# A change to a kernel

A Trainium2 kernel in Tile. Each change is traced through the code before it is run; then its result is given, and at the end why.

## The inputs

From the reference program:

~~~python
D_MODEL = 1024
BATCH = 1
SEQ = 256
DEPTH = 2
CHUNK = 64
N_META = 16
N_A_LAYERS = DEPTH // 2
N_B_LAYERS = DEPTH - N_A_LAYERS
D_RNN = 3 * D_MODEL // 2
N_LRU_BLOCKS = 16
LRU_BLOCK = D_RNN // N_LRU_BLOCKS
LRU_C = 8.0
CONV_A_WIDTH = 4
N_FOX_HEADS = 16
FOX_HEAD_DIM = D_MODEL // N_FOX_HEADS
Q_BLOCK = 128
D_FF = ((8 * D_MODEL // 3 + 255) // 256) * 256
CONV_F_WIDTH = 3
DN_ALPHA = (2 * DEPTH) ** 0.25
DN_BETA = (8 * DEPTH) ** -0.25
LN_EPS = 1e-5
D_FF_2 = 2752
HEAD_DIM = 64
HEAD_SLOTS = 16
NUM_BUCKETS = 32
T5_MAX_EXACT = 16
T5_MAX_DIST = 128
GATHER_Q_BLOCK = 32
RMS_EPS = 1e-6
NEG_INF = -1e30
MLA_HEADS = 8
MLA_NOPE = 64
MLA_ROPE = 32
MLA_V = 64
MLA_Q_LORA = 256
MLA_KV_LORA = 128
ROPE_THETA = 10000.0
NSA_HEADS = 8
NSA_GROUPS = 2
NSA_HPG = NSA_HEADS // NSA_GROUPS
NSA_CMP_LEN = 32
NSA_CMP_STRIDE = 16
NSA_CMP_HID = 256
NSA_SLC_BLOCK = 64
NSA_SLC_TOP = 8
NSA_WINDOW = 512
NSA_FORCED = 1e6
DIL_PAIRS = ((128, 1), (512, 4), (2048, 16))
DIL_HPG = 4
def setup_inputs(seed=0):
    out = dict(first_inputs(seed))
    for name, value in second_inputs(seed + 1).items():
        if name != "x":
            out[name + "_2"] = value
    return out
def setup_inputs(seed=0):
    import zlib
    import numpy as np
    out = dict(_drawn_inputs(seed))
    spreads = {}
    factors = {'a_conv_b': 2.803,
     'a_b_r': 8.0,
     'a_b_i': 8.0,
     'kv_f_b': 3.04,
     'f_conv_b': 6.01,
     'mla_q_norm_g_2': 8.0,
     'mla_kv_norm_g_2': 4.787,
     'mla_qk_g_2': 8.0,
     'nsa_cmp_pe_2': 3.775,
     'nsa_qk_g_2': 8.0,
     'dil_qk_g_2': 8.0,
     'moba_qk_g_2': 8.0}
    for name, (base, spread) in spreads.items():
        noise = np.random.default_rng([zlib.crc32(name.encode()), seed]).standard_normal(out[name].shape)
        drawn = base * np.exp(spread * noise) if base else spread * noise
        out[name] = jnp.asarray(drawn.astype(out[name].dtype))
    for name, factor in factors.items():
        out[name] = (out[name] * factor).astype(out[name].dtype)
    return out
~~~

## The kernel

This version passes the check below. Parts that the changes do not touch are left out, as marked.

~~~python
import math
import concourse.bass as bass
import concourse.tile as tile
from concourse import mybir
F32 = mybir.dt.float32
F32R = mybir.dt.float32r
AF = mybir.ActivationFunctionType
OP = mybir.AluOpType
AX = mybir.AxisListType
PSUM = bass.MemoryType.PSUM
DRAM = bass.MemoryType.DRAM
D = 1024
KC = 8
S = 256
NM = 16
L = S + NM
DR = 1536
DF1 = 2816
DF2 = 2752
ALPHA = math.sqrt(2.0)
NEG = -1e30
class Kernel:
    def __init__(self, tc, a, out, dbg=None):
        self.tc, self.nc, self.a, self.out, self.dbg = tc, tc.nc, a, out, dbg
    def tile(self, shape, tag, dt=F32, bufs=None):
        self.n = getattr(self, "n", 0) + 1
        kw = {} if bufs is None else {"bufs": bufs}
        return self.sb.tile(list(shape), dt, tag=tag, name=f"{tag}_{self.n}", **kw)
    def psum(self, tag="s"):
        self.n = getattr(self, "n", 0) + 1
        return self.pp.tile([128, 512], F32, tag=tag, name=f"p{tag}_{self.n}")
    def big(self, i, shape, dt=F32):
        return self.tile(shape, f"B{i}", dt)
    def split(self, hi, lo, src, hi_eng="act", lo_eng="dve"):
        nc = self.nc
        if hi_eng == "act":
            nc.scalar.copy(hi, src)
        else:
            nc.vector.tensor_copy(hi, src)
        (nc.vector if lo_eng == "dve" else nc.gpsimd).tensor_sub(lo, src, hi)
    def mm3(self, ps, wh, wl, xh, xl, start, stop):
        mm = self.nc.tensor.matmul
        mm(ps, wh, xh, start=start, stop=False)
        mm(ps, wh, xl, start=False, stop=False)
        mm(ps, wl, xh, start=False, stop=stop)
    def raw(self, src, k, w):
        parts = []
        step = min(k, 2048 // w)
        for k0 in range(0, k, step):
            kn = min(step, k - k0)
            t = self.tile([128, kn, w], "raw")
            rows = src[k0 * 128 : (k0 + kn) * 128]
            if len(src.shape) == 2:
                self.nc.sync.dma_start(t, rows.rearrange("(k p) c -> p k c", p=128))
            else:
                n = src.shape[2]
                for g in range(src.shape[1]):
                    self.nc.sync.dma_start(t[:, :, g * n : g * n + n], rows[:, g, :].rearrange("(k p) c -> p k c", p=128))
            parts.append((k0, kn, t))
        return parts
    def wsplit(self, parts, k, c0, w=128):
        hi = self.tile([128, k, w], "wh", F32R)
        lo = self.tile([128, k, w], "wl", F32R)
# ... lines 64 to 70 stand in the diff
                if m % 2 == 0:
                    b = min(256, w - m * 128)
                    parts = self.raw(W[:, c0 + m * 128 : c0 + m * 128 + b], kmax, b)
# ... lines 74 to 84 stand in the diff
        ps = self.psum("g")[:, : T + 2]
        for k in range(KC):
            self.mm3(ps, hi[:, k, :], lo[:, k, :], xh[:, k, :], xl[:, k, :], k == 0, k == KC - 1)
        c = self.tile([128, 2], "ns")
        f = self.tile([128, T], "e")
        nc.vector.tensor_copy(c, ps[:, T : T + 2])
        nc.vector.scalar_tensor_tensor(f, mean, c[:, 0:1], ps[:, :T], op0=OP.mult, op1=OP.subtract)
        nc.vector.tensor_mul(f, f, r)
        nc.scalar.activation(f, f, AF.Identity, bias=c[:, 1:2], scale=-1.0)
        return f
    def gemm_out(self, W, K, xs, epilogue, load=None, mid=None, before=None):
        nk = -(-K // 128)
        groups = [(k0, min(2, nk - k0)) for k0 in range(0, nk, 2)]
        for half in range(2):
            pss = [self.psum("g") for _ in range(4)]
            rawt = {}
            for k0, kn in groups:
                if k0 % 4 == 0:
                    r0, r1 = k0 * 128, min(K, (k0 + 4) * 128)
                    nfull = (r1 - r0) // 128
                    t = self.tile([128, 4, 512], "raw")
                    cs = slice(half * 512, half * 512 + 512)
                    if load:
                        load(t, k0, nfull, cs)
                    elif nfull:
                        self.nc.sync.dma_start(
                            t[:, :nfull, :],
                            W[r0 : r0 + nfull * 128, cs].rearrange("(k p) c -> p k c", p=128),
                        )
                    if r0 + nfull * 128 < r1:
                        self.nc.sync.dma_start(t[: r1 - r0 - nfull * 128, nfull, :], W[r0 + nfull * 128 : r1, cs])
                    rawt = t
                if half == 0 and before:
                    before(k0)
                hi = self.tile([128, kn, 512], "wh", F32R)
                lo = self.tile([128, kn, 512], "wl", F32R)
                rows2 = min(128, K - (k0 + kn - 1) * 128)
                q = k0 % 4
                if rows2 == 128:
                    self.split(hi, lo, rawt[:, q : q + kn, :])
                else:
                    if kn == 2:
                        self.split(hi[:, 0, :], lo[:, 0, :], rawt[:, q, :])
                    self.split(hi[:rows2, kn - 1, :], lo[:rows2, kn - 1, :], rawt[:rows2, q + kn - 1, :])
                last = k0 + kn == nk
                if not last and k0:
                    self.ada(int(K > 2000 and (half, k0) in self.plan["out"]))
                if half == 1 and k0 == 2:
                    if mid:
                        mid()
                for m in range(4):
                    for j in range(kn):
# ... lines 137 to 143 left out
                    if last:
                        epilogue(half * 4 + m, pss[m][:, : xh.shape[-1]])
# ... lines 146 to 155 left out
        ps = self.psum("s")
# ... lines 157 to 160 left out
    def new_x(self, tags=("xh", "xl")):
        self.xh, self.xl = (self.tile([128, KC, L], t, F32R) for t in tags)
    def out_norm(self, W, K, xs, hp, T, gcol, bcol, x0, last=False, early=None, late=None, before=None):
# ... lines 164 to 175 left out
        def ahead(m):
            if early:
                g = gcol[:, m : m + 1]
                nc.scalar.activation(fh[:, m, :T], hp[:, m, :], AF.Copy, scale=g)
                nc.vector.scalar_tensor_tensor(fl[:, m, :T], hp[:, m, :], g, fh[:, m, :T], op0=OP.mult, op1=OP.subtract)
# ... lines 181 to 184 left out
        def add(key, v, eng):
# ... lines 186 to 189 left out
        def epi(m, ps):
# ... lines 191 to 193 left out
            if m < 4:
                nc.vector.scalar_tensor_tensor(hp[:, m, :], x[:, m, :], ALPHA, ps, op0=OP.mult, op1=OP.add)
            else:
# ... lines 197 to 199 left out
                if m < 6:
                    add("S2", q, nc.gpsimd)
                else:
                    st["q", m] = q
        def mid():
# ... lines 205 to 210 left out
            nc.scalar.activation(k, kp, AF.Copy, scale=2.0)
            for c in range(4, 8):
                nc.vector.scalar_tensor_tensor(hp[:, c, :], x[:, c, :], ALPHA, k, op0=OP.mult, op1=OP.subtract)
            for c in range(4):
                nc.gpsimd.tensor_sub(hp[:, c, :], hp[:, c, :], k)
                ahead(c)
                add("S2", square(c), nc.gpsimd)
            st["S1"] = e()
            nc.gpsimd.tensor_add(st["S1"], hp[:, 0, :], hp[:, 1, :])
            add("S1", hp[:, 2, :], nc.gpsimd)
            add("S1", hp[:, 3, :], nc.gpsimd)
        self.gemm_out(W, K, xs, epi, mid=mid, before=before)
# ... lines 223 to 238 left out
        if early:
            self.first = fh, fl, T, mb, r
        if not last:
            self.new_x(*(late or ()))
            xh, xl = (t[:, :, x0 : x0 + T] for t in (self.xh, self.xl))
        for c0 in range(0, KC, 2):
            for c in (c0, c0 + 1):
                nc.vector.tensor_mul(hp[:, c, :], hp[:, c, :], r)
                g, b = gcol[:, c : c + 1], bcol[:, c : c + 1]
                if last:
                    nc.vector.tensor_scalar(x[:, c, :], hp[:, c, :], g, b, op0=OP.mult, op1=OP.add)
# ... lines 250 to 252 left out
                nc.scalar.activation(xh[:, c, :], hp[:, c, :], AF.Identity, bias=b, scale=g)
                nc.vector.tensor_scalar(x[:, c, :], hp[:, c, :], g, b, op0=OP.mult, op1=OP.add)
                nc.vector.tensor_sub(xl[:, c, :], x[:, c, :], xh[:, c, :])
    def warm(self, src):
        t = self.tile([128, 1], "warm")
        self.nc.scalar.activation(t, src[:, 0:1], AF.Abs_reciprocal_sqrt, bias=self.eps_ln, scale=0.0)
    def rsqrt(self, v, eps_col, eps, T, tag="e"):
# ... lines 260 to 262 left out
        nc.scalar.activation(y, v, AF.Abs_reciprocal_sqrt, bias=eps_col, scale=1.0)
        nc.vector.scalar_tensor_tensor(t, v, eps, y, op0=OP.add, op1=OP.mult)
        nc.vector.scalar_tensor_tensor(t, t, -0.5, y, op0=OP.mult, op1=OP.mult)
        nc.vector.scalar_tensor_tensor(y, t, 1.5, y, op0=OP.add, op1=OP.mult)
        return y
    def load_x(self):
# ... lines 269 to 277 left out
        for c in range(KC):
# ... lines 279 to 283 left out
            nc.scalar.copy(self.xh[:, c, :], ps[:, :L])
            nc.vector.tensor_sub(self.xl[:, c, :], ps[:, :L], self.xh[:, c, :])
            nc.scalar.copy(self.x[:, c, :], ps[:, :L])
        self.busy(8)
    def busy(self, n):
        ps = self.psum("s")
        for _ in range(n):
            self.nc.tensor.matmul(ps[:, 0:128], self.onesD, self.onesD, start=True, stop=True)
    def recurrent(self):
# ... lines 293 to 303 left out
        nc.scalar.activation(e, e, AF.Exp, scale=-1.0)
# ... lines 305 to 310 left out
        nc.vector.tensor_scalar(den, lam, -1.0, 0.0, op0=OP.mult, op1=OP.max)
        nc.vector.scalar_tensor_tensor(p, p, 2.0, den, op0=OP.mult, op1=OP.add)
# ... lines 313 to 318 left out
        rec = [self.big(4, [128, 6, L]), self.big(5, [128, 6, L])]
        asum = self.big(2, [128, 6, L])
        tt = self.big(3, [128, 6, L])
        def rec_epi(i, ps):
            m = i - 12
            y = rec[m // 6][:, m % 6, :]
            nc.scalar.activation(y, ps, AF.Identity, bias=cb[:, m : m + 1], scale=cw(3, m))
            for j in (1, 2, 3):
                nc.vector.scalar_tensor_tensor(
                    y[:, j:], ps[:, : L - j], cw(3 - j, m), y[:, j:], op0=OP.mult, op1=OP.add
# ... lines 329 to 331 left out
            if m % 3 == 2 and m > 2:
                gates(m // 3 - 1)
# ... lines 334 to 342 left out
        def gates(sb):
# ... lines 344 to 347 left out
            rhl = self.big(6, [128, 2, 3, L], F32R)
            rh, rl = rhl[:, 0], rhl[:, 1]
            self.split(rh, rl, src)
            for mc_ in range(3):
# ... lines 352 to 355 left out
                for g in range(2):
                    raw = bands[g][:, s2 * 3 + kl[0] : s2 * 3 + kl[0] + nk, mc_ * 128 : mc_ * 128 + 128]
                    self.split(wh[:, g], wl[:, g], raw)
                m = sb * 3 + mc_
                th = []
                for g in range(2):
                    ps = self.psum("s")[:, :L]
                    for j, k in enumerate(kl):
                        self.mm3(ps, wh[:, g, j, :], wl[:, g, j, :], rh[:, k, :], rl[:, k, :], j == 0, j == nk - 1)
                    o = self.tile([128, L], "e")
                    nc.scalar.activation(o, ps, AF.Tanh, bias=(hbr, hbi)[g][:, m : m + 1], scale=0.5)
                    th.append(o)
# ... lines 368 to 371 left out
                nc.scalar.activation(tt[:, mm, :], th[0], AF.Tanh, bias=sp, scale=sp)
                msp = msp2[:, m : m + 1]
                nc.scalar.activation(asum[:, mm, :], th[0], AF.Exp, bias=msp, scale=msp)
                rc = rec[h][:, mm, :]
                nc.vector.scalar_tensor_tensor(rc, th[1], 1.0, rc, op0=OP.add, op1=OP.mult)
                w, t = asum[:, mm, :], tt[:, mm, :]
                nc.vector.scalar_tensor_tensor(w, w, 1.0, t, op0=OP.add, op1=OP.mult)
                nc.vector.scalar_tensor_tensor(t, w, -2.0, w, op0=OP.add, op1=OP.mult)
        def roots():
            nc.scalar.activation(tt, tt, AF.Sqrt, scale=-1.0)
        def lru(m):
            q = rec[m // 6][:, m % 6, :]
            w, t = asum[:, m % 6, :], tt[:, m % 6, :]
            nc.vector.scalar_tensor_tensor(t, t, 0.5, q, op0=OP.mult, op1=OP.mult)
            nc.vector.tensor_scalar(w, w, -1.0, 1.0, op0=OP.mult, op1=OP.add)
            nc.vector.tensor_tensor_scan(q, w, t, 0.0, OP.mult, OP.add)
        W = a["a_w_in"][0]
        blocks = [(0, 128), (128, 128), (256, 256), (512, 512), (1024, 512)]
        self.gemm_in(W, [(DR + c, w) for c, w in blocks], self.xh, self.xl, 0, L, rec_epi)
        g0, g1, g2 = self.big(0, [128, 8, L], F32R), self.big(1, [128, 8, L], F32R), self.big(6, [128, 8, L], F32R)
# ... lines 392 to 395 left out
        after = self.tile([128, 1], "after", bufs=1)
        held = []
        last = [None]
        GG = 1
        def gate_epi(m, ps):
            held.append((m, ps))
            if m < GG:
                return
            if m == GG:
                gates(3)
                roots()
                nc.scalar.activation(after, tt[:, 5, 0:1], AF.Copy, scale=0.0)
            if m > 5:
                lru(m)
            while held:
                m, ps = held.pop(0)
                y = self.tile([128, L], "e")
# ... lines 413 to 415 left out
                self.split(hi, lo, y)
                last[0] = y
        self.gemm_in(W, [(0, 512), (512, 256)], self.xh, self.xl, 0, L, gate_epi)
        def before(k0):
            if 2 <= k0 < 8:
                self.gemm_in(W, [(512 + k0 * 128, 256)], self.xh, self.xl, 0, L, gate_epi, tag="s")
            if k0 == 6:
                self.warm(last[0])
        self.finish_columns()
        ln = self.col_ln
        self.out_norm(
            a["a_w_out"][0], DR, gs, lambda: self.big(2, [128, 8, L]), L, ln[:, 0:8], ln[:, 16:24], 0,
            early=("B4", "B5"), before=before,
        )
    def atanh_series(self, s, shape):
# ... lines 431 to 436 left out
        for d in (13, 11, 9, 7, 5, 3):
            nc.vector.scalar_tensor_tensor(p, p, 1.0 / d, s2, op0=OP.add, op1=OP.mult)
        nc.vector.scalar_tensor_tensor(p, p, 1.0, s, op0=OP.add, op1=OP.mult)
        return p
    def conv_ffn(self, layer):
        nc, a = self.nc, self.a
        cols = self.col_f[layer]
        cw = lambda k, m: cols[k // 2][:, (k % 2) * 44 + m : (k % 2) * 44 + m + 1]
        cb = lambda m: cols[1][:, 44 + m : 45 + m]
        full = layer == 0
        n0, n1 = (0, L) if full else (14, L)
        T = L if full else S
        N = n1 - n0
# ... lines 450 to 455 left out
        W = a["f_w_in"][layer]
        bias = self.t5()
        def conv(m, ps):
            y = self.tile([128, T], "e")
            if full:
                nc.scalar.activation(y, ps, AF.Identity, bias=cb(m), scale=cw(2, m))
                for j in (1, 2):
                    nc.vector.scalar_tensor_tensor(
                        y[:, j:], ps[:, : T - j], cw(2 - j, m), y[:, j:], op0=OP.mult, op1=OP.add
                    )
            else:
                nc.scalar.activation(y, ps[:, 2:], AF.Identity, bias=cb(m), scale=cw(2, m))
                for j in (1, 2):
                    nc.vector.scalar_tensor_tensor(
                        y, ps[:, 2 - j : 2 - j + T], cw(2 - j, m), y, op0=OP.mult, op1=OP.add
                    )
            return y
        for c0 in range(0, DF1, 256):
            w = min(256, DF1 - c0)
            pg = self.raw(W[:, c0 : c0 + w], KC, w)
            pv = self.raw(W[:, DF1 + c0 : DF1 + c0 + w], KC, w)
            for j in range(w // 128):
                ys = []
                for parts, m in ((pg, c0 // 128 + j), (pv, 22 + c0 // 128 + j)):
                    hi, lo = self.wsplit(parts, KC, j * 128)
                    if c0 == 0:
                        ps = self.first_tile(hi, lo)
                    else:
                        ps = self.psum("g")[:, :N]
                        for k in range(KC):
                            self.mm3(ps, hi[:, k, :], lo[:, k, :], self.xh[:, k, n0:n1], self.xl[:, k, n0:n1], k == 0, k == KC - 1)
                    ys.append(conv(m, ps))
                y, v = ys
                nc.scalar.activation(y, y, AF.Gelu_apprx_tanh)
                nc.gpsimd.tensor_mul(y, y, v)
                hi, lo = gs(c0 // 128 + j)
                self.split(hi, lo, y, lo_eng="pool")
            self.ada(int(c0 // 256 in self.plan["conv"]))
            if full and c0 // 256 in (0, 3, 6):
                next(bias, None)
        self.warm(y)
        hp = self.big(6, [128, 8, T])
        ln = self.col_ln[:, 32 + layer * 8 : 56 + layer * 8]
        if not full:
            self.X = self.x[:, :, NM:]
            self.sq = []
            self.ahead(0, 0)
        self.out_norm(a["f_w_out"][layer], DF1, gs, hp, T, ln[:, 0:8], ln[:, 16:24], L - T, not full, *(("xh", "xl"), (("B4", "B5"),)) if full else ())
    def fox(self):
        nc, a = self.nc, self.a
        W = a["kv_w"]
        kT = self.big(0, [128, 8, L])
        qT = self.big(1, [128, 8, 258])
        V = self.big(2, [128, 2, D])
        VX = self.big(3, [128, 2, D])
        vbd, vM = VX[:64, 0, :], VX[:16, 1, :]
        def k_epi(m, ps):
            nc.scalar.copy(kT[:, m, :], ps)
        def v_epi(i, ps):
            m = i - 8
            v = self.tile([128, L], "e")
            nc.scalar.copy(v, ps)
            pt = self.psum("s")
            self.transpose(pt[:, 0:128], v[:, 16:144])
            self.transpose(pt[:, 128:256], v[:, 144:272])
            self.transpose(pt[:16, 256:384], v[:, 0:16])
            ms = slice(m * 128, m * 128 + 128)
            nc.vector.tensor_copy(V[:, :, ms], pt[:, 0:256].rearrange("p (a b) -> p a b", a=2))
            nc.vector.tensor_copy(vM[:, ms], pt[:16, 256:384])
        def q_epi(m, ps):
            nc.scalar.activation(qT[:, m, :], ps, AF.Copy, scale=-0.125)
        def vb(g):
            ps = self.psum("s")
            gsl = slice(g * 512, g * 512 + 512)
            nc.tensor.matmul(ps[:64, :], selR, vM[:, gsl], start=True, stop=True)
            v4 = lambda x: x.rearrange("p (c h d) -> p c h d", h=2, d=64)
# ... lines 532 to 540 stand in the diff
                nc.sync.dma_start(fc, a["const_fox"])
                selR, vmask, selL, maskL, ehot = fc[:16, 0:64], fc[:64, 64:66], fc[:16, 66:98], fc[:32, 98:114], fc[:, 114:130]
                wf = self.tile([128, KC, 16], "wf", bufs=1)
                nc.sync.dma_start(wf, W[:, 2048:2064].rearrange("(k p) c -> p k c", p=128))
                fb = self.tile([16, 1], "fb", bufs=1)
                nc.sync.dma_start(fb, a["kv_f_b"].rearrange("(p o) -> p o", o=1))
                ps = self.psum("s")
                for k in range(KC):
                    nc.tensor.matmul(ps[:16, :L], wf[:, k, :], self.x[:, k, :], start=k == 0, stop=k == KC - 1)
                y = self.tile([16, L], "e")
                t = self.tile([16, L], "e")
                s = self.tile([16, L], "e")
                nc.scalar.activation(y, ps[:16, :L], AF.Identity, bias=fb, scale=1.0)
                nc.scalar.activation(t, y, AF.Tanh, scale=0.5)
                nc.scalar.activation(t, t, AF.Abs)
                nc.vector.tensor_scalar_add(s, t, 3.0)
                nc.vector.reciprocal(s, s)
                nc.vector.scalar_tensor_tensor(s, t, -1.0, s, op0=OP.add, op1=OP.mult)
                p = self.atanh_series(s, [16, L])
                nc.vector.tensor_scalar_min(y, y, 0.0)
                nc.vector.scalar_tensor_tensor(y, p, 2.0, y, op0=OP.mult, op1=OP.add)
                one = self.tile([16, L], "e")
                nc.vector.memset(one, 1.0)
                cc = self.tile([16, L], "m5", bufs=1)
                nc.vector.tensor_tensor_scan(cc, one, y, 0.0, OP.mult, OP.add)
                cr = self.tile([128, 416], "m4", F32R, bufs=1)
                z = self.tile([128, 416], "p")
                nc.vector.memset(z, 0.0)
                nc.vector.tensor_copy(cr, z)
                eh = self.tile([128, 16], "eh", F32R, bufs=1)
                nc.vector.tensor_copy(eh, ehot)
                for o0, n in ((0, 144), (144, L)):
                    for b in (0, 64):
                        nc.vector.tensor_copy(cr[b : b + 16, o0 : o0 + n], cc[:, :n])
                        nc.vector.tensor_sub(cr[b + 32 : b + 48, o0 : o0 + n], cc[:, :n], cr[b : b + 16, o0 : o0 + n])
                O = self.tile([128, 8, 258], "xh")
                oh = self.tile([128, 8, 258], "xl", F32R)
                ol = self.big(6, [128, 8, 258], F32R)
# ... lines 579 to 602 stand in the diff
        self.out_norm(a["b_w_out"][0], D, lambda k: (oh[:, k, :], ol[:, k, :]), hp, 258, ln[:, 8:16], ln[:, 24:32], 14, early=("B1", "B2"))
    def fox_first(self, qT, kT, vM, cc, selL, maskL, O):
        nc = self.nc
        qb = self.tile([128, 8, 32], "e")
        qf = qb.rearrange("p c j -> p (c j)")
        nc.vector.memset(qb, 0.0)
        nc.vector.tensor_copy(self.diag(qf[0:64], 0), qT[0:64, :, 0:2])
        nc.vector.tensor_copy(self.diag(qf[64:128], 2), qT[64:128, :, 0:2])
        ps = self.psum("s")
        for c in range(KC):
            nc.tensor.matmul(ps[:32, :16], qb[:, c, :], kT[:, c, 0:16], start=c == 0, stop=False)
        nc.tensor.matmul(ps[:32, :16], selL, cc[:, 0:16], start=False, stop=True)
        yield
        pl = self.tile([32, 16], "e")
        st = self.tile([32, 2], "st")
        self.softmax(pl, ps[:32, :16], maskL, st[:, 0:1], st[:, 1:2])
        nc.vector.tensor_scalar_mul(pl, pl, st[:, 1:2])
        yield
        ps = self.psum("s")
        self.transpose(ps[:16, :32], pl)
        plT = self.tile([16, 32], "e")
        nc.vector.tensor_copy(plT, ps[:16, :32])
        yield
        ps = self.psum("s")
        for c in range(KC):
            nc.tensor.matmul(ps[:, c * 32 : c * 32 + 32], vM[:, c * 128 : c * 128 + 128], plT, start=True, stop=True)
        nc.vector.tensor_copy(O[0:64, :, 0:2], self.diag(ps[0:64, 0:256], 0))
        nc.vector.tensor_copy(O[64:128, :, 0:2], self.diag(ps[64:128, 0:256], 2))
    def fox_pair(self, c, qT, kT, V, vbd, cr, eh, cmask, pmT, O):
        nc = self.nc
        ctx = {}
        def S(hh):
            h = c * 2 + hh
            r = slice(64 * hh, 64 * hh + 64)
            if hh == 0:
                ctx["PM"] = self.tile([128, 2, 2, 16], "pm", bufs=2)
            ps = self.psum("s")
            nc.tensor.matmul(ps[:, :416], eh[r, h : h + 1].to_broadcast([64, 128]), cr[r, :], start=True, stop=False)
            nc.tensor.matmul(ps[:, 0:144], qT[r, c, 2:130], kT[r, c, 0:144], start=False, stop=False)
            nc.tensor.matmul(ps[:, 144:416], qT[r, c, 130:258], kT[r, c, 0:272], start=False, stop=True)
            P = self.tile([128, 416], "p")
            st = self.tile([128, 4], "st")
            for i, sl in enumerate((slice(0, 144), slice(144, 416))):
                self.softmax(P[:, sl], ps[:, sl], cmask[:, sl], st[:, 2 * i : 2 * i + 1], st[:, 2 * i + 1 : 2 * i + 2])
                nc.vector.tensor_scalar_mul(P[:, sl], P[:, sl], st[:, 2 * i + 1 : 2 * i + 2])
            nc.gpsimd.tensor_copy(ctx["PM"][:, :, hh, :], P[:, 0:288].rearrange("p (a b) -> p a b", a=2)[:, :, 0:16])
            ctx[hh] = P
        def F(hh):
            P = ctx[hh]
            ps = self.psum("s")
            self.transpose(ps[:, 0:128], P[:, 16:144])
# ... lines 654 to 664 left out
        def Vs():
# ... lines 666 to 673 left out
            nc.scalar.copy(O[:, c, 2:258], ps[:, :256])
# ... lines 675 to 678 left out
    def softmax(self, P, ps, mask, mx, rden):
        nc = self.nc
        nc.vector.tensor_tensor_reduce(
            out=P, in0=ps, in1=mask, op0=OP.add, op1=OP.min, scale=1.0, scalar=3.0e38, accum_out=mx
        )
        nc.scalar.activation(P, P, AF.Exp, bias=mx, scale=-1.0, accum_out=rden)
        nc.vector.reciprocal(rden, rden)
    def ada(self, n):
# ... lines 687 to 689 left out
        for _ in range(min(n, 72 - self.ada_i)):
# ... lines 691 to 700 left out
            for k in range(4):
# ... lines 702 to 704 left out
                else:
                    nc.vector.scalar_tensor_tensor(s, t[:, k, :], c, s, op0=OP.mult, op1=OP.add)
            if k0 == 0:
                continue
            self.late.append((self.ada_i + 1, 18 * l + b, lambda l=l, b=b, s=s: self.ada_sums(l, b, s)))
    def ada_sums(self, l, b, s):
        nc = self.nc
        ps = self.psum("s")
# ... lines 713 to 717 left out
        nc.scalar.activation(e, ps[:, 0:128], AF.Copy, scale=float(D))
# ... lines 719 to 726 left out
        self.late.append((self.ada_i + 1, 18 * l + b, columns))
    def ada_late(self, unit=0):
        while self.late:
            k = next((k for k, (due, u, f) in enumerate(self.late) if u < unit or self.ada_i >= due), None)
            if k is None:
                break
            self.late.pop(k)[2]()
    def scales(self, l, n):
# ... lines 735 to 737 left out
        G = self.tile([128, 8], "G")
        g0 = 64 + (l * 3 + n) * 8
        self.nc.vector.scalar_tensor_tensor(
            G, mod[:, n * 24 + 8 : n * 24 + 16], 1.0, self.col_ln[:, g0 : g0 + 8], op0=OP.add, op1=OP.mult
# ... lines 742 to 747 left out
        xh, xl = (self.tile([128, KC, S + 2], t, F32R) for t in tags)
# ... lines 749 to 752 left out
    def ahead_x(self, m):
        G, sh, xh, xl, _ = self.pre
        x = self.X[:, m, :]
        self.nc.scalar.activation(xh[:, m, :S], x, AF.Copy, scale=G[:, m : m + 1])
        self.nc.vector.scalar_tensor_tensor(xl[:, m, :S], x, G[:, m : m + 1], xh[:, m, :S], op0=OP.mult, op1=OP.subtract)
    def modulate(self, G, sh, tags):
        nc = self.nc
        xh, xl = (self.tile([128, KC, S], t, F32R) for t in tags)
# ... lines 761 to 765 left out
        for c0 in range(0, KC, 2):
            t = self.tile([128, 2, S], "p")
            nc.vector.tensor_mul(t, self.X[:, c0 : c0 + 2, :], r.unsqueeze(1).to_broadcast([128, 2, S]))
            for j in range(2):
                c = c0 + j
                nc.scalar.activation(xh[:, c, :], t[:, j, :], AF.Identity, bias=sh[:, c : c + 1], scale=G[:, c : c + 1])
                nc.vector.tensor_scalar(
                    t[:, j, :], t[:, j, :], G[:, c : c + 1], sh[:, c : c + 1], op0=OP.mult, op1=OP.add
# ... lines 774 to 776 left out
    def squares(self, m):
        q = self.tile([128, S], "e")
        self.nc.scalar.activation(q, self.X[:, m, :], AF.Square)
        if m == 0 or m > 5:
            self.sq.append(q)
        else:
            self.nc.gpsimd.tensor_add(self.sq[0], self.sq[0], q)
    def residual(self, gate, then):
# ... lines 785 to 787 left out
        def epi(m, ps):
            x = self.X[:, m, :]
            nc.vector.scalar_tensor_tensor(x, ps, gate[:, m : m + 1], x, op0=OP.mult, op1=OP.add)
# ... lines 791 to 795 left out
    def swiglu(self, l, f):
# ... lines 797 to 799 left out
        gate = self.tile([128, 8], "G")
        nc.vector.tensor_scalar_mul(gate, self.mod[l][:, 48 * f + 16 : 48 * f + 24], 0.5)
# ... lines 802 to 810 left out
        W = a["ffn_w_in_2"][l, f]
        for c0 in range(0, DF2, 256):
            w = min(256, DF2 - c0)
            pa = self.raw(W[:, c0 : c0 + w], KC, w)
            pb = self.raw(W[:, DF2 + c0 : DF2 + c0 + w], KC, w)
            for j in range(-(-w // 128)):
# ... lines 817 to 819 left out
                else:
                    hi = self.tile([128, KC, 128], "wh", F32R)
                    lo = self.tile([128, KC, 128], "wl", F32R)
                    for o, p in ((0, pa), (jw, pb)):
                        for k0, kn, t in p:
                            self.split(
# ... lines 826 to 830 left out
                for hi, lo in ops:
# ... lines 832 to 834 left out
                    ps.append(p)
                y = self.tile([128, S], "e")
                if c0 == 0:
# ... lines 838 to 843 left out
                    nc.vector.scalar_tensor_tensor(y, v, b[:, 1:2], y, op0=OP.add, op1=OP.mult)
                    hi, lo = gs(j)
                    self.split(hi, lo, y, lo_eng="pool")
# ... lines 847 to 856 left out
                self.split(hi, lo, y[:jw], lo_eng="pool")
            self.ada(int(c0 // 256 in self.plan["swiglu"]))
        self.warm(v)
        self.gemm_out(a["ffn_w_out_2"][l, f], DF2, gs, self.residual(gate, {(0, 0): True, (0, 1): (1, 0), (1, 0): True}.get((l, f))))
    def gemm_tm(self, W, k_n, xh, xl, c0, w, epilogue):
        nc = self.nc
        ps = [self.psum("g")[:, :w] for _ in range(2)]
        step = 2
        parts = self.raw(W[:, c0 : c0 + w] if len(W.shape) == 2 else W, k_n, w)
        for k0, kn, t in parts:
            for j0 in range(0, kn, step):
# ... lines 868 to 870 left out
                self.split(hi, lo, t[:, j0 : j0 + jn, :])
# ... lines 872 to 879 left out
        for tt in range(2):
            epilogue(tt, ps[tt])
    def rsqrt_narrow(self, st):
# ... lines 883 to 886 left out
        nc.scalar.activation(y, st, AF.Abs_reciprocal_sqrt, bias=self.eps_rms, scale=1.0)
        nc.vector.scalar_tensor_tensor(t, st, 1e-6, y, op0=OP.add, op1=OP.mult)
        nc.vector.scalar_tensor_tensor(t, t, -0.5, y, op0=OP.mult, op1=OP.mult)
        nc.vector.scalar_tensor_tensor(st, t, 1.5, y, op0=OP.add, op1=OP.mult)
    def head_ms(self, st, x):
        nc = self.nc
        sq = self.tile([128, x.shape[1], x.shape[2]], "p")
        nc.scalar.activation(sq, x, AF.Square, scale=x.shape[2] ** -0.5)
        nc.vector.tensor_reduce(out=st, in_=sq, op=OP.add, axis=AX.X)
    def pipeline(self, jobs, fill=None):
        n = len(jobs)
        for i in range(-2, n + 3):
            for stage, at in ((0, i + 2), (1, i), (2, i - 2), (3, i - 3)):
                if 0 <= at < n and jobs[at][stage]:
                    jobs[at][stage]()
            if fill and 0 <= i < n:
                fill(i)
    def attn_probs(self, ps, b0, b1, gates=None):
# ... lines 905 to 907 left out
        for i, (sl, b) in enumerate(((slice(0, 128), b0), (slice(128, 384), b1))):
            mx, rd = st[:, 2 * i : 2 * i + 1], st[:, 2 * i + 1 : 2 * i + 2]
            self.softmax(P[:, sl], ps[:, sl], b, mx, rd)
            if gates is None:
                nc.vector.tensor_scalar_mul(P[:, sl], P[:, sl], rd)
            else:
                nc.vector.tensor_scalar(P[:, sl], P[:, sl], rd, gates[i], op0=OP.mult, op1=OP.mult)
# ... lines 915 to 918 left out
        ps = self.psum("s")
# ... lines 920 to 929 left out
    def scores(self, qT, kT):
        ps = self.psum("s")
        mm = self.nc.tensor.matmul
        mm(ps[:, 0:128], qT[:, 0:128], kT[:, 0:128], start=True, stop=True)
        mm(ps[:, 128:384], qT[:, 128:256], kT, start=True, stop=True)
        return ps
    def even_mixer(self, l):
        nc, a = self.nc, self.a
        xh, xl, _ = self.modulate(*self.scales(l, 1), ("xh", "xl"))
        j = l // 2
        W = a["ev_w_in_2"][j]
        z = [self.big(0, [128, 1720]), self.big(1, [128, 1720])]
        def block(c0, w):
            def epi(t, ps):
                nc.scalar.copy(z[t][:, c0 : c0 + w], ps)
            self.gemm_tm(W, KC, xh, xl, c0, w, epi)
        block(0, 416)
        st = []
        for t in range(2):
            s = self.tile([128, 3], "st0")
            junk = self.tile([128, 256], "e")
            nc.scalar.activation(junk, z[t][:, 0:256], AF.Square, scale=1.0 / 16, accum_out=s[:, 0:1])
            nc.scalar.activation(junk[:, :128], z[t][:, 256:384], AF.Square, scale=128**-0.5, accum_out=s[:, 1:2])
            nc.scalar.activation(junk[:, :32], z[t][:, 384:416], AF.Square, scale=32**-0.5, accum_out=s[:, 2:3])
            self.rsqrt_narrow(s)
            st.append(s)
# ... lines 956 to 960 left out
        next(cmp)
        kf, spare = self.mla_norm(z, st, q, kv, tab)
        next(cmp)
        block(1440, 280)
        next(cmp)
        oh = self.tile([128, KC, S], "xh", F32R)
        ol = self.tile([128, KC, S], "xl", F32R)
        st = []
        for t in range(2):
# ... lines 970 to 974 left out
            st.append(s)
        side, nsa = self.nsa_jobs(z, st, oh, ol, cmp, spare)
        mla = self.mla_jobs(q, kf, kv, oh, ol)
        def fill(i):
            next(side, None)
            self.ada(self.plan["even"][i])
        self.pipeline(mla + nsa, fill)
# ... lines 982 to 988 left out
        self.gemm_out(Wo, D, lambda k: (oh[:, k, :], ol[:, k, :]), self.residual(self.mod[l][:, 40:48], (l, 1)), rawload)
    def put_o(self, oh, ol, ps):
        o = self.tile([128, S], "e")
        self.nc.vector.tensor_copy(o, ps)
        self.split(oh, ol, o, lo_eng="pool")
    def mla_low(self, j, z, st):
# ... lines 995 to 1011 left out
        ps = [self.psum("s"), self.psum("s")]
# ... lines 1013 to 1020 left out
        for i in range(3):
            src = ps[i // 2][:, (i % 2) * 256 : (i % 2) * 256 + 256]
            f = self.tile([128, 256], "e")
            nc.scalar.activation(ch[:, i, :], src, AF.Copy, scale=mc[:, i : i + 1])
# ... lines 1025 to 1027 left out
    def mla_up(self, j, ch):
# ... lines 1029 to 1031 left out
        def q_epi(c0, w):
# ... lines 1033 to 1035 left out
        for c0, w in ((0, 512), (512, 256)):
            self.gemm_tm(a["mla_w_uq_2"][j], 2, ch[:, 0:2], ch[:, 3:5], c0, w, q_epi(c0, w))
# ... lines 1038 to 1063 left out
    def mla_jobs(self, q, kf, kv, oh, ol):
# ... lines 1065 to 1068 left out
        jobs = []
        for c in range(4):
            ctx = {}
            def Ts(c=c, ctx=ctx):
                qk = self.tile([96, 2, 2, 256], ("wh", "wl")[c % 2])
                for n, src, perm, gain in (("q", q, self.J, mc[0:96, 9:10]), ("k", kf, self.ident, None)):
# ... lines 1075 to 1083 left out
                    if gain is not None:
                        nc.scalar.activation(xf, ps[:96, :], AF.Copy, scale=gain)
# ... lines 1086 to 1093 left out
            def Vs(c=c, ctx=ctx):
# ... lines 1095 to 1098 left out
                self.put_o(oh[:, c, :], ol[:, c, :], po[:, 0:256])
            for i in range(2):
                jobs.append((None if i else Ts, lambda i=i, f=Ss: f(i), lambda i=i, f=Fs: f(i), Vs if i else None))
        return jobs
# ... lines 1103 to 1112 left out
    def nsa_compress(self, j, z):
# ... lines 1114 to 1121 left out
        for i, zc in enumerate((928, 1056)):
# ... lines 1123 to 1136 left out
            Xcs.append(Xc)
        yield
        ws = []
        for i in range(2):
            for h in range(2):
# ... lines 1142 to 1144 left out
                ws.append(t)
# ... lines 1146 to 1158 left out
        yield
        ps = self.psum("s")
# ... lines 1161 to 1164 left out
        nc.scalar.activation(hf, ps[:, 0:128], AF.Tanh, scale=0.5)
        nc.vector.scalar_tensor_tensor(hf, hf, 1.0, ps[:, 0:128], op0=OP.add, op1=OP.mult)
        ps = self.psum("s")
# ... lines 1168 to 1177 left out
        nc.scalar.activation(junk, kv[:, 0, :], AF.Square, scale=0.125, accum_out=s[:32])
        self.rsqrt_narrow(s)
        yield
# ... lines 1181 to 1186 left out
        ps = self.psum("s")
# ... lines 1188 to 1190 left out
        yield kcb, vb, valid
    def nsa_jobs(self, z, st, oh, ol, cmp, spare):
# ... lines 1193 to 1201 left out
        def side():
            pk = self.psum("s")
            for t in range(2):
# ... lines 1205 to 1213 left out
                nc.scalar.activation(
                    F[:, 0:4, t * 128 : t * 128 + 128], ps.rearrange("p (c n) -> p c n", c=4), AF.Copy, scale=mc[:, 3:4]
# ... lines 1216 to 1221 left out
            yield
            for t in range(2):
                g = self.tile([128, 24], "gt0")
                nc.scalar.activation(g, z[t][:, 1696:1720], AF.Tanh, scale=0.5)
                nc.vector.tensor_scalar(g, g, 0.5, 0.5, op0=OP.mult, op1=OP.add)
# ... lines 1227 to 1230 left out
                gt.append(g)
            yield
            kcb, vb[0], valid = next(cmp)
            yield
# ... lines 1235 to 1248 left out
            yield
# ... lines 1250 to 1253 left out
            nc.scalar.activation(lf, lf, AF.Exp, scale=-1.0)
            nc.vector.tensor_reduce(out=s[:, 1, :], in_=lf, op=OP.add, axis=AX.X)
# ... lines 1256 to 1264 left out
            yield
            for c2 in range(2):
                ps = self.psum("g")
                for cc in range(2):
                    for t in range(2):
                        src = lc[:, t, 2 * c2 + cc].rearrange("p g n -> p (g n)")
                        o = cc * 256 + t * 128
# ... lines 1272 to 1275 left out
        jobs = []
        mm = nc.tensor.matmul
        for c in range(4):
            ctx = {}
            for g in range(2):
                for b in range(2):
# ... lines 1282 to 1289 left out
                    def Vs(c=c, g=g, b=b, ctx=ctx):
# ... lines 1291 to 1298 left out
                        if g == 1 and b == 1:
                            mm(po[:, 0:256], vb[0].rearrange("p g d -> p (g d)"), pct[c], start=False, stop=True)
                            self.put_o(oh[:, 4 + c, :], ol[:, 4 + c, :], po[:, 0:256])
                    jobs.append((None, Ss, Fs, Vs))
        return side(), jobs
    def odd_mixer(self, l):
        nc, a = self.nc, self.a
        xh, xl, _ = self.modulate(*self.scales(l, 1), ("xh", "xl"))
# ... lines 1307 to 1309 left out
        qT = self.big(3, [128, 8, 256])
        kT = self.big(4, [128, 8, 256])
        T1 = self.big(5, [128, 8, 256])
        T2 = self.big(6, [128, 8, 256])
        O = self.big(1, [128, 4, S])
# ... lines 1315 to 1317 left out
        W = a["od_w_in_2"][j]
# ... lines 1319 to 1324 left out
        def flips(dst, cs, z, z0, perm, gain):
            for i, c in enumerate(cs):
# ... lines 1327 to 1331 left out
                if gain is not None:
                    nc.scalar.activation(dst[:, c, :], ps[:, 0:256], AF.Copy, scale=gain)
# ... lines 1334 to 1352 left out
        def cols(base, pp):
            return W[:, base : base + 768].rearrange("k (g s c) -> k g s c", s=2, c=128)[:, :, pp, :]
        for pp in range(2):
            cs = [pp, 2 + pp, 4 + pp]
            z = block(cols(0, pp), qk(6))
            flips(qT, cs, z, 0, self.J, mc[:, 5:6])
            z = block(cols(768, pp), qk(6))
            flips(kT, cs, z, 0, self.ident, None)
            block(cols(1536, pp), keep(384 * pp))
            self.dilated(pp, qT, kT, v, T1, T2, O)
        z = block(W[:, 2304:2688], qk(6))
        flips(qT, [6, 7], z, 0, self.J, mc[:, 7:8])
        flips(kT, [6], z, 2, self.ident, None)
        def last(t, ps):
# ... lines 1367 to 1371 left out
        z = block(W[:, 2688:3072], last)
        flips(kT, [7], z, 0, self.ident, None)
        o8 = self.tile([128, 8, 256], "xl", F32R)
        for pp in range(2):
            self.split(o8[:, pp, :], o8[:, 4 + pp, :], O[:, pp, :], lo_eng="pool")
        jobs = []
        for pp in range(2):
            ctx = {}
            def Ss(i, pp=pp, ctx=ctx):
                r = slice(64 * i, 64 * i + 64)
                Th = T2[:, 4 + 2 * pp + i, :]
                ps = self.scores(qT[r, 6 + pp, :], kT[r, 6 + pp, :])
# ... lines 1384 to 1392 left out
            for i in range(2):
                jobs.append((None, lambda i=i, f=Ss: f(i), lambda i=i, f=Fs: f(i), Vs if i else None))
        self.pipeline(jobs, lambda i: self.ada(self.plan["moba"][i]))
# ... lines 1396 to 1398 left out
    def dilated(self, pp, qT, kT, v, T1, T2, O):
        nc = self.nc
        pts, Ps = [], []
        for i in range(2):
# ... lines 1403 to 1408 left out
            for g in range(3):
# ... lines 1410 to 1414 left out
                nc.tensor.matmul(a0, qT[r, c, 0:128], kT[r, c, 0:128], start=True, stop=True)
                nc.tensor.matmul(a1, qT[r, c, 128:256], kT[r, c, :], start=True, stop=True)
                for t, (ps, P, b) in enumerate(((a0, P0[:, g, :], Th[:, 128:256]), (a1, P1[:, g, :], Th))):
                    nc.vector.tensor_tensor_reduce(
                        out=P, in0=ps, in1=b, op0=OP.add, op1=OP.min, scale=1.0, scalar=3.0e38, accum_out=st[:, t, g : g + 1]
# ... lines 1420 to 1422 left out
            for t, P in enumerate((P0, P1)):
                nc.scalar.activation(P, P, AF.Exp, bias=m[:, 0, t : t + 1], scale=-1.0, accum_out=m[:, 1, t : t + 1])
# ... lines 1425 to 1427 left out
            Ps.append((P0, P1))
        for P0, P1 in Ps:
            pts.append([self.flip3(P0[:, g, :], P1[:, g, 0:128], P1[:, g, 128:256]) for g in range(3)])
# ... lines 1431 to 1442 left out
        nc.scalar.copy(O[:, pp, :], po[:, 0:256])
    def t5(self):
# ... lines 1445 to 1450 left out
        oh, e = both[:33], both[64:80]
        nc.sync.dma_start(oh, a["const_t5"].rearrange("p (i c) -> p i c", i=4))
        yield
        for i in range(4):
            ps = self.psum("s")
            nc.tensor.matmul(ps[:16, :384], tab, oh[:, i, :], start=True, stop=True)
            nc.scalar.copy(e[:, i, :], ps[:16, :384])
        yield
# ... lines 1459 to 1473 left out
    def setup(self):
# ... lines 1475 to 1484 left out
        nc.scalar.activation(t, self.eps_ln[:, 0:1], AF.Tanh)
        self.eps_rms = self.eps_ln[:, 1:2]
        self.eps_ln = self.eps_ln[:, 0:1]
        self.x = self.tile([128, KC, L], "x", bufs=1)
# ... lines 1489 to 1501 left out
    def load_columns2(self):
# ... lines 1503 to 1505 left out
        sa, sb = (self.tile([128, 4, 128], "p") for _ in range(2))
        self.staged = []
        def put(dst, name, pieces):
            self.staged.append((name, dst, self.stage(dst, pieces)))
# ... lines 1510 to 1527 left out
        self.staged.append(("misc", misc, 51))
    def finish_columns(self):
# ... lines 1530 to 1535 left out
        for i in (3, 5, 7):
            nc.vector.scalar_tensor_tensor(t[:, i : i + 1], t[:, i : i + 1], -0.125, t[:, i + 1 : i + 2], op0=OP.mult, op1=OP.mult)
        nc.vector.scalar_tensor_tensor(t[:, 9:10], t[:, 9:10], -(96**-0.5), t[:, 10:11], op0=OP.mult, op1=OP.mult)
# ... lines 1539 to 1546 left out
    def run(self, upto=99):
# ... lines 1548 to 1550 left out
            tc.tile_pool(name="ps", bufs=1, space=PSUM) as self.pp,
            tc.tile_pool(name="dram", bufs=1, space=DRAM) as self.dp,
        ):
# ... lines 1554 to 1556 left out
            def tile_(shape, tag, dt=F32, bufs_=None, **kw):
                b = kw.get("bufs", bufs_)
# ... lines 1559 to 1571 left out
            def psum(tag="s"):
                self.n += 1
                return self.pp.tile([128, 512], F32, tag="p" + tag, name=f"p{tag}_{self.n}", bufs=pb[tag])
# ... lines 1575 to 1667 left out
def kernel(**inputs):
# ... lines 1669 to 1674 left out
    args = {
# ... lines 1676 to 1678 left out
    with tile.TileContext(nc) as tc:
        Kernel(tc, args, out).run()
    r = run_bass_kernel_spmd(nc, [arrays], core_ids=[0])
    return r.results[0]["out_0"]
~~~

## The check

Each version is built for the chip and then run in the instruction-level simulator with its race detector on. The run must end, and the outputs must be finite and agree with the reference within bounds. A version can fail by a data race, a semaphore race, a deadlock, NaN or inf, wrong values, a read of memory that it has not written, or a refusal by the build. The simulator fills memory that was never written with NaN and refuses most reads of bytes that still belong to an earlier tile. Tile gives a tile its slot at its first write; tiles of one tag take their slots in the order in which the code first writes them, while other ready work may be reordered; a deadlock over slots is found when the kernel is built.

## Change 1, to the kernel above

~~~diff
--- before.py
+++ after.py
@@ -64,7 +64,10 @@
         for k0, kn, t in parts:
             self.split(hi[:, k0 : k0 + kn, :], lo[:, k0 : k0 + kn, :], t[:, :, c0 : c0 + w])
         return hi, lo
-    def gemm_in(self, W, cols, xh, xl, n0, n1, epilogue, first=False, tag="g"):
+    def gemm_in(self, *args, **kw):
+        for _ in self.gemm_steps(*args, **kw):
+            pass
+    def gemm_steps(self, W, cols, xh, xl, n0, n1, epilogue, first=False, tag="g"):
         kmax = W.shape[0] // 128
         for c0, w in cols:
             for m in range(w // 128):
@@ -74,11 +77,13 @@
                 hi, lo = self.wsplit(parts, kmax, (m % 2) * 128)
                 if first and m < 4:
                     epilogue(c0 // 128 + m, self.first_tile(hi, lo))
+                    yield
                     continue
                 ps = self.psum(tag)[:, : n1 - n0]
                 for k in range(kmax):
                     self.mm3(ps, hi[:, k, :], lo[:, k, :], xh[:, k, n0:n1], xl[:, k, n0:n1], k == 0, k == kmax - 1)
                 epilogue(c0 // 128 + m, ps)
+                yield
     def first_tile(self, hi, lo):
         nc = self.nc
         xh, xl, T, mean, r = self.first
@@ -532,9 +537,18 @@
             for h in range(2):
                 nc.vector.tensor_scalar_mul(v4(vbd[:, gsl])[:, :, h, :], v4(ps[:64, :])[:, :, h, :], vmask[:, h : h + 1])
         Wq = a["b_w_in"][0]
+        last = [None]
+        def sg_epi(i, ps):
+            m = i - 8
+            y = self.tile([128, 258], "e")
+            nc.scalar.activation(y, ps, AF.Tanh, scale=0.5)
+            nc.vector.tensor_scalar(y, y, 0.5, 0.5, op0=OP.mult, op1=OP.add)
+            nc.gpsimd.tensor_mul(y, y, O[:, m, :])
+            self.split(oh[:, m, :], ol[:, m, :], y)
+            last[0] = y
         for g in range(2):
-            self.gemm_in(W, [(512 * g, 512)], self.xh, self.xl, 0, L, k_epi, g == 0)
             if g == 0:
+                self.gemm_in(W, [(0, 512)], self.xh, self.xl, 0, L, k_epi, True)
                 cmask = self.tile([128, 416], "m1", bufs=1)
                 nc.sync.dma_start(cmask, a["const_foxmask"])
                 fc = self.tile([128, 130], "m0", bufs=1)
@@ -579,24 +593,29 @@
                 pmTs = [self.tile([64, 256], f"m{2 + i}", bufs=1) for i in range(2)]
                 for t in pmTs:
                     nc.gpsimd.memset(t, 0.0)
-            self.gemm_in(Wq, [(512 * g, 512)], self.xh, self.xl, 14, L, q_epi)
+            if g == 0:
+                self.gemm_in(Wq, [(0, 512)], self.xh, self.xl, 14, L, q_epi)
             self.gemm_in(W, [(1024 + 512 * g, 512)], self.xh, self.xl, 0, L, v_epi)
             vb(g)
             jobs = []
             for c in range(4 * g, 4 * g + 4):
                 jobs += self.fox_pair(c, qT, kT, V, vbd, cr, eh, cmask, pmTs[c % 2], O)
-            first = self.fox_first(qT, kT, vM, cc, selL, maskL, O)
-            self.pipeline(jobs, (lambda i: next(first, None)) if g else None)
-        def sg_epi(i, ps):
-            m = i - 8
-            y = self.tile([128, 258], "e")
-            nc.scalar.activation(y, ps, AF.Tanh, scale=0.5)
-            nc.vector.tensor_scalar(y, y, 0.5, 0.5, op0=OP.mult, op1=OP.add)
-            nc.gpsimd.tensor_mul(y, y, O[:, m, :])
-            self.split(oh[:, m, :], ol[:, m, :], y)
-            last[0] = y
-        last = [None]
-        self.gemm_in(Wq, [(1024, 512), (1536, 512)], self.xh, self.xl, 14, L, sg_epi)
+            if g == 0:
+                steps = (
+                    self.gemm_steps(W, [(512, 512)], self.xh, self.xl, 0, L, k_epi),
+                    self.gemm_steps(Wq, [(512, 512)], self.xh, self.xl, 14, L, q_epi),
+                )
+            else:
+                first = self.fox_first(qT, kT, vM, cc, selL, maskL, O)
+                gates = self.gemm_steps(Wq, [(1024, 512), (1536, 512)], self.xh, self.xl, 14, L, sg_epi)
+                steps = (first, gates)
+            def fill(i):
+                if g:
+                    next(first, None)
+                next(steps[1] if g else steps[i // 4], None)
+            self.pipeline(jobs, fill)
+        for _ in gates:
+            pass
         self.warm(last[0])
         hp = self.big(0, [128, 8, 258])
         ln = self.col_ln
~~~

### Trace

1. The diff, hunk by hunk.
 - Hunk 1: `gemm_in` becomes a loop that drains a new generator, `gemm_steps`. The body is the same, with tags "raw", "wh", "wl" and PSUM tag "g".
 - Hunk 2: a `yield` follows each `epilogue`, in both the `first_tile` branch and the ordinary branch.
 - Hunk 3: `sg_epi` and `last` move above the loop over `g`. The K gemm runs in full only for g = 0, columns 0 to 511.
 - Hunk 4: the Q gemm runs in full only for g = 0. The second K and Q halves become generators stepped by `fill` inside the first pipeline. The gate gemm, columns 1024 to 2047 of `Wq`, is stepped by `fill` inside the second pipeline, and what remains is drained after the loop. Buffers touched are kT (B0), qT (B1), O (tag "xh"), oh ("xl"), ol (B6) and tag "e".

2. Does draining the generator equal the old `gemm_in`? In the `first` branch the code is `epilogue(...)`, `yield`, `continue`; resuming after the yield reaches `continue`, so no second epilogue runs. In the other branch the yield is the last statement of the body. For one block of 512 columns, m = 0, 1, 2, 3, giving four yields. The for loop over the generator visits them all. K for g = 0 passes `True` in the position of `first`, as `g == 0` did. Equivalent.

3. Are the second K and Q halves complete before they are read? In the g = 0 pipeline, n = 2 jobs × 4 pairs = 8, if `fox_pair` returns two jobs per pair (its end is left out; S(hh) and F(hh) are per half, Vs per pair). `fill` is called for i = 0..7 by `if fill and 0 <= i < n`. `next(steps[i // 4], None)` then calls K at i = 0..3 and Q at i = 4..7. The K generator's `c0 // 128 + m` is 4 + m: 4, 5, 6, 7. The first `next` does tile 4, the fourth does tile 7. Q likewise gives 4 to 7. All eight tiles are issued before the g = 1 part starts, and the generators being suspended at their last yield loses no work. Chunks 4 to 7 of kT and qT are disjoint from chunks 0 to 3, which the g = 0 jobs read through `qT[r, c, ...]` and `kT[r, c, ...]`. `fox_first` reads `qT[0:64, :, 0:2]` for all chunks only in g = 1. These moved writes reach every reader.

4. Can the raw tile held across a yield be lost? `parts = self.raw(...)` is taken for even m and used again for m + 1 on the next trip. With b = 256 and kmax = 8, `step = min(8, 2048 // 256)` = 8, so one raw tile covers both. The printed pipeline stages S, F and `fox_first` allocate "pm", "p", "st", "e" and PSUM "s", none of them "raw". The other stage lines, 654 to 673, are left out. In the printed lines nothing takes a "raw" tile between the two trips.

5. Is the closure naming sound? `fill` reads `first`, `steps` and `g` when called, inside the same trip of the loop. For g = 0 the branch `if g:` skips `first`. `gates` is set at g = 1, before `for _ in gates`. `sg_epi` refers to O, oh and ol, which are assigned in the g = 0 block before any gate step runs. Names resolve.

6. What does a gate step read, and who has written it by then? `sg_epi` runs `nc.gpsimd.tensor_mul(y, y, O[:, m, :])` with m = i − 8, over all 258 columns of chunk m. O has two printed writers: `nc.scalar.copy(O[:, c, 2:258], ps[:, :256])` in Vs, columns 2 to 257 only; and the last stretch of `fox_first`, `nc.vector.tensor_copy(O[0:64, :, 0:2], ...)` and its twin for partitions 64 to 127, columns 0 and 1 of all chunks. The creation line `O = self.tile([128, 8, 258], "xh")` is followed by oh, ol and the pmTs memsets; no memset of O is among them.

7. Run the g = 1 fills by hand. `fox_first` has three yields, so its stretches are: first `next`, scores; second, softmax; third, transpose; fourth, the matmuls and the writes of columns 0:2.
 - i = 0: `next(first)` issues the scores only. `next(gates)` runs tile m = 0 and calls `sg_epi(8, ps)`, which reads O[:, 0, 0:258]. Columns 2:258 came from Vs of pair 0 during g = 0. Columns 0:2 have no writer earlier in the code.
 - i = 1 and i = 2: the same for chunks 1 and 2.
 - i = 3: `next(first)` goes first and writes columns 0:2; chunk 3 is then whole.

 Tile derives dependencies from the accesses as traced, so the write at i = 3 becomes a write after the earlier reads. It is ordered behind them and cannot be pulled forward to feed them.

8. Are the later chunks better off? Vs sits on the second job of a pair, as stage 3, with `(3, i - 3)`. For c = 4 that is job 1, issued at i = 4 ahead of `fill(4)`, so chunk 4 is whole. For c = 5 it is job 3, issued at i = 6; but `fill(5)` has already called `sg_epi` for m = 5 and read O[:, 5, 2:258] with no writer. For c = 6 (i = 8, against fill 6) and c = 7 (i = 10, against fill 7) the gap is the same. The pipeline's tail after i = 7 calls no `fill`, and the drain after the loop finds no tile left, since eight gate steps fit exactly into eight fills. So most of three chunks is read too early as well.

9. What lies in those bytes? O takes its slot at its first write, Vs of pair 0. The tag "xh" was used before by `new_x` with shape [128, 8, 272], 8704 bytes a partition against O's 8256. Whichever slot of the tag is taken, columns 0:2 of chunk 0 either still belong to an earlier tile or were never written. On the first reading the simulator refuses the access; on the second the bytes hold the NaN fill of unwritten memory. Either way it is a read of bytes the tile has not written.

10. Could a slot deadlock on "e" or PSUM "g" stop the build first? `pl` lives from the second to the third `next` of `fox_first`, with one gate's y between. The setup already keeps y, t and s of tag "e" alive together, so one extra in between is small. Gate PSUM tiles use tag "g", while the printed pair stages and `fox_first` use "s". No cycle shows in the printed lines; the buffer counts are left out.

11. Weighing: the uncovered reads in steps 7 and 8 are fixed by code order and hold on every schedule. The earliest is the gate of chunk 0 at `fill(0)`, three fills before columns 0:2 are written; chunks 5 to 7 follow. A slot deadlock stays only a faint possibility. The forecast is a failure on a read of O bytes not yet written.

Verdict before the run: it reads memory that it has not written, or goes out of bounds (chance of passing: 3 in 100).

### Result

The version read memory that it had not written, or went out of bounds.

~~~text
RuntimeError: Attempt to read data for sbuf tensor xh_673_4788 (id: 528) accessed memory that's potentially conflicting with
  - xh_576_4118 (line 28, 
~~~

## Trying a fix

Steps 7 to 9 found it: xh_673_4788 (id 528) is O, tag "xh", and xh_576_4118 is the earlier tile still owning its unwritten bytes; the message is cut after "line 28". Gate steps must follow both O writers, so delaying the first until `fill(3)` suffices.

~~~diff
--- before.py
+++ after.py
@@ -613,5 +613,6 @@
                 if g:
                     next(first, None)
-                next(steps[1] if g else steps[i // 4], None)
+                if not g or i > 2:
+                    next(steps[1] if g else steps[i // 4], None)
             self.pipeline(jobs, fill)
         for _ in gates:
~~~

At i = 3 the fourth `next(first, None)` writes columns 0:2 before gate 0. Gates 0 to 4 run at i = 3 to 7, chunk 4 likely written at i = 4; gates 5 to 7 drain after every Vs. Five interleaved "e" tiles and raw tiles held across yields could meet unknown buffer counts in left-out lines. Gate tiles no longer overlap `pl`, so that risk looks moderate. Chance of passing: 85 in 100.

The patched version passed the check.

The pass bears out the cause. The patch cures the fault: gate 0 follows the fourth `next(first, None)`, and gates 5 to 7 follow the whole pipeline. That chunk 4 is written at i = 4 rested on the left-out return of `fox_pair`; the patched gate of chunk 4 runs at i = 7, so the pass shows only that the chunk is written by then. Fills 0 to 2 lose their gate steps and three gates leave the pipeline, though only the multiply by O had to wait. The patched version was not run on a chip.

## Why change 1 failed

Most reads of a tile's bytes, a `tensor_mul`'s input among them, must follow, in code order, a write of each of those bytes; unwritten ones may still belong to an earlier tile of the tag. The rule is the checker's, stated in the check and shown by the message. In the first kernel all gates ran after both pipelines. A chip, not run, would multiply old bytes into oh and ol: the traced order puts these reads ahead of the writes.

The trace in hindsight. The forecast was right, by the real cause. Steps 6 and 7 decided it, on printed lines; step 8 found the second early read, chunks 5 to 7. The patched version has neither. Step 9 left two endings open; the message settles the refused read of another tile's bytes. Step 10's slot doubt rested on left-out buffer counts; the patched version builds with five gate steps still inside the second pipeline, which does not test gate tiles beside `pl`. Steps 3, 4 and 8 rested partly on left-out lines of `fox_pair`; the patched version keeps the same generator stepping for the K and Q halves, but its gate of chunk 4 runs at i = 7, so it does not test step 8's claim that the chunk is whole at i = 4.

To carry over. When a consumer is moved into a pipeline's fill, list every writer of each slice it reads, including a separate generator that fills a few columns, and compare the trip at which each writes with the trip of the read.
